# A change to a kernel

A Trainium2 kernel in Tile. Each change is traced through the code before it is run; then its result is given, and at the end why.

## The inputs

From the reference program:

~~~python
D_MODEL = 4096
BATCH = 1
SEQ = 256
DEPTH = 1
D_MIX = D_MODEL
RWKV_W = D_MIX // 2
CONV_W = D_MIX - RWKV_W
HEAD_SIZE = 64
N_HEADS = RWKV_W // HEAD_SIZE
LORA_W = 96
LORA_A = 96
CONV_K = 31
NORM_EPS = 1e-6
LN_EPS = 1e-5
GN_EPS = 1e-5 * HEAD_SIZE
SHIFT_COLS = 3 * RWKV_W + LORA_W + LORA_A
IN_COLS = SHIFT_COLS + RWKV_W + 2 * CONV_W + CONV_W
kernel_name = "hybrid_rwkv7_conformer_parallel"
_first_inputs = setup_inputs
_narrow_inputs = setup_inputs
~~~

The reference program's inputs, by name, type and shape:

~~~text
x: float32 [1, 256, 4096]
norm_pre_g: float32 [4096]
w_in: float32 [4096, 14528]
mu_shift: float32 [6336]
w0: float32 [2048]
w_lora_up: float32 [96, 2048]
a0: float32 [2048]
a_lora_up: float32 [96, 2048]
k_k: float32 [2048]
k_a: float32 [2048]
r_k: float32 [32, 64]
lnx_g: float32 [2048]
lnx_b: float32 [2048]
conv_w: float32 [31, 2048]
conv_b: float32 [2048]
cln_g: float32 [2048]
cln_b: float32 [2048]
w_pw2: float32 [2048, 2048]
b_pw2: float32 [2048]
w_out: float32 [4096, 4096]
norm_post_g: float32 [4096]
~~~

## The kernel

This version passes the check below. Parts that the changes do not touch are left out, as marked.

~~~python
from contextlib import ExitStack
import numpy as np
import concourse.bass as bass
import concourse.tile as tile
from concourse import mybir
from concourse._compat import with_exitstack
F32 = mybir.dt.float32
F32R = mybir.dt.float32r
AF = mybir.ActivationFunctionType
ALU = mybir.AluOpType
AX = mybir.AxisListType
PSUM = bass.MemoryType.PSUM
DRAM = bass.MemoryType.DRAM
P = 128
T = 256
D = 4096
W = 2048
NK = D // P
LORA = 96
CK = 31
CH = 32
NCH = T // CH
BN = 512
KC = 2
COL = dict(r=0, k=2048, v=4096, low=6144, g=6336, gv=8384, gg=10432, gc=12480)
PT = 2
RL0 = (BN + 2 * LORA) // 2
WARM = 8
SLACK = 0.0
CREDIT = 1500.0
HI_LEAD, LO_LEAD = 4, 3
APART = 4
X_EVERY = 8
MANUAL = {mybir.EngineType.PE, mybir.EngineType.DVE, mybir.EngineType.Activation}
DECAY = float(np.exp(-0.5))
PV = {}
_o = 0
for _n, _w in (("mu", 48), ("w0", 16), ("a0", 16), ("k_k", 16), ("k_a", 16),
               ("r_k", 16), ("lnx_g", 16), ("lnx_b", 16), ("conv_b", 16), ("cln_g", 16),
               ("cln_b", 16), ("conv_w", 16 * CK)):
    PV[_n] = (_o, _o + _w)
    _o += _w
PV_N = _o
CS = {}
_o = 0
for _n, _w in (("ident", 128), ("mask", 128), ("mean", 128), ("rst", NCH * (CH + 1)),
               ("bones", 128), ("eye", 16 * CH)):
    CS[_n] = (_o, _o + _w)
    _o += _w
CS_N = _o
def constants():
    c = np.zeros((P, CS_N), np.float32)
    p = np.arange(P)
    a, b = CS["ident"]
    c[:, a:b] = np.eye(P)
    a, b = CS["mask"]
    s = (p % CH)[:, None]
    j = np.arange(CH)[None, :]
    c[:, a:b] = np.concatenate([j >= s, j > s, j > s, j >= s], axis=1)
    a, b = CS["bones"]
    c[:, a:b] = (p[:, None] // 64) == (p[None, :] // 64)
    a, b = CS["mean"]
    c[:, a:b] = 1.0 / W
    a, b = CS["rst"]
    c[:, a:b] = (np.arange(NCH * (CH + 1)) % (CH + 1) != 0)[None, :]
    a, b = CS["eye"]
    l = np.arange(16)[None, :, None] % 8
    k = np.arange(CH)[None, None, :]
    c[:, a:b] = (k == 4 * l + (p // 32)[:, None, None]).reshape(P, 16 * CH)
    return c
class Meter:
    def __init__(self, eng, cost):
        self.eng = eng
        self.cost = cost
        self.ns = 0.0
    def __getattr__(self, name):
        f = getattr(self.eng, name)
        def g(*args, **kw):
            self.ns += self.cost(name, args, kw)
            return f(*args, **kw)
        return g
def _free(ap):
    n = 1
    for d in ap.shape[1:]:
        n *= d
    return n
def dve_cost(name, args, kw):
    n = _free(kw["in_"] if "in_" in kw else (kw["out"] if "out" in kw else args[0]))
    if name == "reciprocal":
        return 6.3 * n + 70
    if name in ("memset", "tensor_copy"):
        return 0.53 * n + 70
    if name == "scalar_tensor_tensor":
        return 1.04 * n + 130
    return 1.04 * n + 70
_table = [None]
def act_cost(name, args, kw):
    t = kw["func"]
    ns = 0.0
    if t not in (AF.Copy, AF.Identity, AF.Square) and t != _table[0]:
        _table[0] = t
        ns = 1290.0
    ap = sum(not isinstance(kw.get(k, 1.0), float) for k in ("scale", "bias"))
    return 0.84 * _free(kw["out"]) + 90 + 93 * ap + ns
def pe_cost(name, args, kw):
    n = _free(args[0])
    if name == "transpose":
        return 55.0
    if args[1].dtype == F32R:
        return 0.417 * n + 3.0
    return max(1.69 * n, 80.0) if args[1].shape[0] == P else 45.0
class Side:
    def __init__(self, meters, turn):
        self.turn = turn
        self.lanes = {}
        self.meters = meters
        self.base = [-1e9] * len(meters)
    def add(self, lane, gen):
        self.lanes.setdefault(lane, []).append(gen)
    def one(self, lane):
        q = self.lanes.get(lane)
        while q:
            r = next(q[0], "end")
            if r == "end":
                q.pop(0)
                continue
            return r
        return "wait"
    def step(self):
        self.turn()
        pe = self.meters[-1].ns
        for i, m in enumerate(self.meters[:-1]):
            self.base[i] = max(self.base[i], pe - m.ns - CREDIT)
        room = lambda: all(m.ns + b < pe + SLACK for m, b in zip(self.meters[:-1], self.base))
        lanes = sorted(self.lanes)
        while lanes and room():
            lanes = [l for l in lanes if room() and self.one(l) == 0]
    def drain(self, cond):
        while cond():
            self.turn()
            if all([self.one(l) == "wait" for l in sorted(self.lanes)]):
                assert not cond()
    def busy(self):
        return any(self.lanes.values())
@with_exitstack
def hybrid(ctx: ExitStack, tc, a, out):
# ... lines 147 to 149 left out
    vec = Meter(nc.vector, dve_cost)
    pe = Meter(nc.tensor, pe_cost)
    one = ctx.enter_context(tc.tile_pool(name="one", bufs=1))
    wp = ctx.enter_context(tc.tile_pool(name="wp", bufs=3))
    xp = ctx.enter_context(tc.tile_pool(name="xp", bufs=1))
    cvp = ctx.enter_context(tc.tile_pool(name="cvp", bufs=1))
    ptp = ctx.enter_context(tc.tile_pool(name="ptp", bufs=2))
    dr = ctx.enter_context(tc.tile_pool(name="dr", bufs=1, space=DRAM))
    ps_acc = ctx.enter_context(tc.tile_pool(name="ps_acc", bufs=4, space=PSUM))
    ps_tp = ctx.enter_context(tc.tile_pool(name="ps_tp", bufs=2, space=PSUM))
    ps_ch = ctx.enter_context(tc.tile_pool(name="ps_ch", bufs=1, space=PSUM))
    c_dr = dr.tile([4, P, 2, 512], F32, name="c_dr")
    y_dr = dr.tile([8, P, 512], F32, name="y_dr")
    sgc_dr = dr.tile([4, P, 1024], F32, name="sgc_dr")
    rec_dr = dr.tile([2, NCH, P, 4, 4, P], F32, name="rec_dr")
    bv_dr = dr.tile([8, P, 512], F32, name="bv_dr")
    n_dr = dr.tile([8, 4, 8, CH, CH], F32, name="n_dr")
    x_dr = dr.tile([8, 4, 8, CH, CH], F32, name="x_dr")
    cst = one.tile([P, CS["bones"][0]], F32, name="cst")
    pv = one.tile([P, PV_N], F32, name="pv")
    mlow = one.tile([LORA, 2], F32, name="mlow")
    def cs(n):
        return cst[:, CS[n][0]:CS[n][1]]
    def par(n, i):
        return pv[:, PV[n][0] + i:PV[n][0] + i + 1]
    omu = one.tile([P, 48], F32, name="omu")
    oka = one.tile([P, 16], F32, name="oka")
    omlow = one.tile([LORA, 2], F32, name="omlow")
    eps = one.tile([P, 3], F32, name="eps")
    rstd = one.tile([P, 2], F32, name="rstd")
    ss2 = one.tile([P, 2, D // BN], F32, name="ss2")
    lowh = one.tile([LORA, 2, T], F32R, name="lowh")
    lowl = one.tile([LORA, 2, T], F32R, name="lowl")
    bones = one.tile([P, P], F32R, name="bones")
    csum = one.tile([P, T], F32, name="csum")
    ident = cs("ident")
    def load_params():
        nc.sync.dma_start(out=cst, in_=a["cst"][:, 0:CS["bones"][0]])
        rw["bones"] = rw["pool"].tile([P, P], F32, name="c_sq", bufs=1)
        nc.sync.dma_start(out=rw["bones"], in_=a["cst"][:, CS["bones"][0]:CS["bones"][1]])
        nc.sync.dma_start(out=pv, in_=a["pv"])
        nc.sync.dma_start(out=mlow, in_=a["mlow"])
    def derive_params():
        hi_of(bones, rw["bones"])
        mu0, mu1 = PV["mu"]
        vec.tensor_scalar(out=omu, in0=pv[:, mu0:mu1], scalar1=-1.0, scalar2=1.0, op0=ALU.mult, op1=ALU.add)
        k0, k1 = PV["k_a"]
        vec.tensor_scalar(out=oka, in0=pv[:, k0:k1], scalar1=-1.0, scalar2=1.0, op0=ALU.mult, op1=ALU.add)
        vec.tensor_scalar(out=omlow, in0=mlow, scalar1=-1.0, scalar2=1.0, op0=ALU.mult, op1=ALU.add)
    def turn():
        tpn[0] -= tpf[0]
        tpf[0] = 0
    side = Side((vec, sca, pe), turn)
    st = {}
    rw = {}
# ... lines 205 to 207 left out
    def tp_get(shape):
        tpn[0] += 1
        return ps_tp.tile(shape, F32, name="tp")
    def tp_put():
        tpf[0] += 1
    ptn = [0]
    def pt_get(shape):
        ptn[0] += 1
        return ptp.tile(shape, F32, name="pt")
    def pt_put():
        ptn[0] -= 1
    def pt_wait():
        while ptn[0] >= PT:
            yield "wait"
    def tp_wait():
        while tpn[0] >= 2:
            yield "wait"
    def hi_of(hi, src):
        act(out=hi, in_=src, func=AF.Copy)
    def lo_of(lo, src, hi):
        vec.tensor_tensor(out=lo, in0=src, in1=hi.bitcast(F32), op=ALU.subtract)
    xT_v = a["xT"].rearrange("(kt p) t -> p kt t", p=P)
    xk_v = a["x"].rearrange("(tt p) d -> p tt d", p=P)
    XTAG = ["c_ar", "c_q", "c_bkt", "c_uv"]
    def x_load(i):
        if i < 4:
            st["xc"] = rw["pool"].tile([P, 4, T + 1], F32, name=XTAG[i], bufs=1)
        elif i % 2 == 0:
            st["xc"] = rw["pool"].tile([P, 8, T + 1], F32, name="c_st", bufs=2)
        o = 4 * (i % 2) if i > 3 else 0
        t = st["xc"][:, o:o + 4, :]
        if i == 0:
            for k in range(KC):
                (nc.sync if k else nc.scalar).dma_start(out=t[:, k, :], in_=xT_v[:, k, :])
                load(0, k)
            for k in range(KC):
                load(1, k)
            nc.sync.dma_start(out=t[:, KC:4, :], in_=xT_v[:, KC:4, :])
        else:
            nc.sync.dma_start(out=t, in_=xT_v[:, 4 * i:4 * i + 4, :])
        st["xr", i] = t
    def x_hi(kt):
        act(out=st["lh"][:, kt, :], in_=st["xr", kt // 4][:, kt % 4, 0:T], func=AF.Identity, scale=st["xr", kt // 4][:, kt % 4, T:T + 1])
    def x_lo(kt):
        vec.scalar_tensor_tensor(out=st["ll"][:, kt, :], in0=st["xr", kt // 4][:, kt % 4, 0:T], scalar=st["xr", kt // 4][:, kt % 4, T:T + 1],
                                 in1=st["lh"][:, kt, :].bitcast(F32), op0=ALU.mult, op1=ALU.subtract)
    def x_rows(i):
        t = rw["pool"].tile([P, D // 4], F32, name=("c_y", "t_bk")[i % 2], bufs=1)
        nc.sync.dma_start(out=t, in_=xk_v[:, i // 4, (i % 4) * (D // 4):(i % 4 + 1) * (D // 4)])
        st["xs", i] = t
    def x_sq(i):
        t = st["xs", i]
        act(out=t, in_=t, func=AF.Square, accum_out=ss2[:, i // 4, i % 4:i % 4 + 1])
    def job_rstd():
        s1 = one.tile([P, 2], F32, name="s1")
        vec.tensor_reduce(out=s1, in_=ss2[:, :, 0:4], axis=AX.X, op=ALU.add)
        yield
        act(out=s1, in_=s1, func=AF.Sqrt, scale=1.0 / D, bias=eps[:, 0:1])
        yield
        vec.reciprocal(out=rstd, in_=s1)
        st["rstd"] = True
        yield
    def job_low(pl):
        lowT = rw["pool"].tile([LORA, 2, T], F32, name="t_0", bufs=1)
        yield from tp_wait()
        tp = tp_get([P, 2, T])
        for i in range(2):
            for tt in range(2):
                pe.transpose(tp[0:LORA, i, tt * P:(tt + 1) * P], pl[:, tt, i * LORA:(i + 1) * LORA], ident)
        yield
        for i in range(2):
            act(out=lowT[:, i, :], in_=tp[0:LORA, i, :], func=AF.Identity, scale=omlow[:, i:i + 1])
        yield
        for i in range(2):
# ... lines 282 to 291 left out
        yield
        rw["low"] = True
    MUO = dict(r=0, k=16, v=32)
    def transposes(tp, src, half):
        for q in range(2):
            for tt in range(2):
                c0 = (half * 2 + q) * P
                pe.transpose(tp[:, q, tt * P:(tt + 1) * P], src[:, tt, c0:c0 + P], ident)
    def job_shift(kind, g, pt):
        rp = rw["pool"]
        for half in range(2):
            u = 2 * g + half
            while u >= 2 and not rw.get(("prepd", u - 2)):
                yield "wait"
            dst = rp.tile([P, 2 * T], F32, name="s_" + kind, bufs=2)
# ... lines 307 to 312 left out
            for q in range(2):
                act(out=dv[:, q, :], in_=tp[:, q, :], func=AF.Identity, scale=omu[:, m + q:m + q + 1])
            yield
            for q in range(2):
                vec.scalar_tensor_tensor(out=dv[:, q, 1:], in0=tp[:, q, 0:T - 1], scalar=par("mu", m + q),
                                         in1=dv[:, q, 1:], op0=ALU.mult, op1=ALU.add)
            tp_put()
# ... lines 320 to 323 left out
    HS = [slice(0, 64), slice(64, 128)]
    BS = [slice(0, 32), slice(64, 96)]
    KS = [slice(32, 64), slice(96, 128)]
    VR = (BS, KS)
    UR = (KS, BS)
    DIAG = ((0, 0), (1, 1), (1, 0), (0, 1))
    C1 = CH + 1
    def e2(x):
        return x.rearrange("p (g e) t -> p g e t", e=2)
    def c3(x):
        return x[:, 0:512].rearrange("p (c t) -> p c t", t=CH)
    def hold(t):
        vec.memset(t, 0.0)
    def crossed(out, in_):
        nc.gpsimd.dma_start(out=out[HS[0]], in_=in_[HS[0]])
        for q in range(2):
            nc.gpsimd.dma_start(out=out[HS[1], q * T:(q + 1) * T], in_=in_[HS[1], (1 - q) * T:(2 - q) * T])
    def head_sums(src, tag):
        rp = rw["pool"]
        hi = rp.tile([P, 512], F32R, name="t_1", bufs=1)
        hi_of(hi, src)
        yield
        lo = rp.tile([P, 512], F32R, name=tag, bufs=1)
# ... lines 347 to 350 left out
        sums = tp_get([P, 512])
        pe.matmul(sums, bones, hi, start=True, stop=False)
        pe.matmul(sums, bones, lo, start=False, stop=True)
        yield
        return sums
    def job_prep(u):
        rp = rw["pool"]
        lw = rp.tile([LORA, 2, T], F32, name="t_bk", bufs=1)
# ... lines 359 to 364 left out
        lwh = rp.tile([LORA, 2, T], F32R, name="t_0", bufs=1)
        lwl = rp.tile([LORA, 2, T], F32R, name="t_1", bufs=1)
# ... lines 367 to 370 left out
        sw = rp.tile([P, 16, C1], F32, name="t_sw", bufs=1)
        vec.memset(sw[:, :, 0:1], 0.0)
        av = rp.tile([P, 512], F32, name="t_a", bufs=1)
        for i in range(2):
            yield from tp_wait()
            z = tp_get([P, 2, T])
            for q in range(2):
                qc = slice(q * P, (q + 1) * P)
                pe.matmul(z[:, q, :], lwh[:, i, qc], lowh[:, i, :], start=True, stop=False)
                pe.matmul(z[:, q, :], lwh[:, i, qc], lowl[:, i, :], start=False, stop=False)
                pe.matmul(z[:, q, :], lwl[:, i, qc], lowh[:, i, :], start=False, stop=True)
            yield
            for q in range(2):
                if i == 0:
                    act(out=sw[:, q * 8:(q + 1) * 8, 1:C1], in_=z[:, q, :].rearrange("p (c t) -> p c t", t=CH),
                        func=AF.Sigmoid, bias=par("w0", u * 2 + q))
                else:
                    act(out=av[:, q * T:(q + 1) * T], in_=z[:, q, :], func=AF.Sigmoid, bias=par("a0", u * 2 + q))
            tp_put()
        yield
        pi_ = rp.tile([P, 16, C1], F32, name="t_pi", bufs=1)
        for q in range(2):
            vec.tensor_tensor_scan(out=pi_[:, q * 8:(q + 1) * 8, :].rearrange("p c t -> p (c t)"),
                                   data0=cs("rst"),
                                   data1=sw[:, q * 8:(q + 1) * 8, :].rearrange("p c t -> p (c t)"),
                                   initial=0.0, op0=ALU.mult, op1=ALU.add)
            yield 0
        while not all((k, u) in rw for k in "krv"):
            yield "wait"
        ks, rs, vs = (rw[(k, u)] for k in "krv")
        ksv = ks.rearrange("p (q t) -> p q t", q=2)
        rsv = rs.rearrange("p (q t) -> p q t", q=2)
        t0 = rp.tile([P, 512], F32, name="t_0", bufs=1)
        t0v = t0.rearrange("p (q t) -> p q t", q=2)
        for q in range(2):
            act(out=t0v[:, q, :], in_=ksv[:, q, :], func=AF.Square, scale=par("k_k", u * 2 + q))
        yield
        pt_ = rp.tile([P, 16, C1], F32, name="t_sw", bufs=1)
        act(out=pt_, in_=pi_, func=AF.Exp, scale=-DECAY)
        yield
        act(out=pi_, in_=pi_, func=AF.Exp, scale=DECAY)
        sp = yield from head_sums(t0, "t_bk")
        t1 = rp.tile([P, 512], F32, name="t_1", bufs=1)
        act(out=t1, in_=sp, func=AF.Sqrt)
        tp_put()
        yield
        vec.tensor_scalar(out=t1, in0=t1, scalar1=1e-12, scalar2=None, op0=ALU.max)
        for q in range(4):
            vec.reciprocal(out=t1[:, q * P:(q + 1) * P], in_=t1[:, q * P:(q + 1) * P])
            yield 0
        kkn = rp.tile([P, 512], F32, name="t_0", bufs=1)
        for q in range(2):
            vec.scalar_tensor_tensor(out=kkn[:, q * T:(q + 1) * T], in0=ksv[:, q, :], scalar=par("k_k", u * 2 + q),
                                     in1=t1[:, q * T:(q + 1) * T], op0=ALU.mult, op1=ALU.mult)
            yield 0
        qd, un = u // 4, u % 4
        if un == 0:
            rw["quad", qd] = dict(pc=rp.tile([P, 4, 16], F32, name="c_pc", bufs=2))
        pc = rw["quad", qd]["pc"][:, un]
        ar = rp.tile([P, 16, 64], F32, name="c_ar", bufs=1)
        qs = rp.tile([P, 2, NCH, 64], F32, name="c_q", bufs=1)
        bkt = rp.tile([P, NCH, 2, 64], F32, name="c_bkt", bufs=1)
        uv = rp.tile([P, NCH, 2, 64], F32, name="c_uv", bufs=1)
        bk = rp.tile([P, NCH, 2, 64], F32, name="t_bk", bufs=1)
        ar4 = ar.rearrange("p (g e) (x t) -> p g (e x) t", e=2, x=2)
        bk8 = bk.rearrange("p (g e) q (x t) -> p g (e q x) t", e=2, x=2)
        vec.tensor_tensor(out=ar4[:, :, 1:3], in0=e2(c3(kkn)), in1=e2(pt_[:, :, 0:CH]), op=ALU.mult)
        yield 0
        kh = rp.tile([P, 512], F32, name="t_1", bufs=1)
        for q in range(2):
            act(out=kh[:, q * T:(q + 1) * T], in_=av[:, q * T:(q + 1) * T], func=AF.Identity,
                scale=par("k_a", u * 2 + q), bias=oka[:, u * 2 + q:u * 2 + q + 1])
        vec.tensor_tensor(out=ar4[:, :, 0::3], in0=e2(c3(rs)), in1=e2(pt_[:, :, 1:C1]), op=ALU.mult)
        yield 0
        for q in range(2):
            nc.gpsimd.dma_start(out=rec_dr[qd, :, :, un, 0, q * 64:q * 64 + 64].rearrange("c p x -> p c x"), in_=ar[:, q * 8:q * 8 + 8, :])
        vec.tensor_tensor(out=kkn, in0=kkn, in1=av, op=ALU.mult)
        yield 0
        for q in range(2):
            qc = slice(q * 8, q * 8 + 8)
            vec.tensor_tensor(out=bk8[:, :, 2 * q + 1:2 * q + 5:3], in0=e2(c3(kkn)[:, qc]), in1=e2(pi_[:, qc, 1:C1]), op=ALU.mult)
        yield
        vec.tensor_tensor(out=kh, in0=kh, in1=ks, op=ALU.mult)
        yield 0
        for q in range(2):
            qc = slice(q * 8, q * 8 + 8)
            vec.tensor_tensor(out=bk8[:, :, 2 * q:2 * q + 6:5], in0=e2(c3(kh)[:, qc]), in1=e2(pi_[:, qc, 1:C1]), op=ALU.mult)
        yield 0
        vec.tensor_copy(out=pc, in_=pt_[:, :, CH])
        yield
        bq = rp.tile([P, 512], F32, name="t_0", bufs=1)
        while tpn[0] > 0:
            yield "wait"
        qp = [tp_get([P, NCH, 64]) for _ in range(2)]
        for c in range(NCH):
            for q, h in DIAG:
                pe.matmul(qp[h][HS[q], c, :], bk[HS[h], c, q, :], ar[HS[h], q * 8 + c, :], start=True, stop=True)
        for q in range(2):
            vec.scalar_tensor_tensor(out=bq[:, q * T:(q + 1) * T], in0=rsv[:, q, :], scalar=par("r_k", u * 2 + q),
                                     in1=kh[:, q * T:(q + 1) * T], op0=ALU.mult, op1=ALU.mult)
        yield
        for h in range(2):
            vec.tensor_tensor(out=e2(qs[:, h]), in0=e2(qp[h]),
                              in1=cs("mask").rearrange("p (e j) -> p e j", e=2).unsqueeze(1).broadcast_to([P, 4, 2, 64]), op=ALU.mult)
            tp_put()
            yield 0
        for y in range(4):
            x = y % 2
            nc.gpsimd.dma_start(out=n_dr[u, y].rearrange("(h g) k j -> k h g j", h=2),
                                in_=qs[y * CH:(y + 1) * CH, :, 1 - x::2, x * CH:(x + 1) * CH])
        rw[("n", u)] = True
        for h in range(2):
            nc.gpsimd.dma_start(out=rec_dr[qd, :, :, un, 1, h * 64:h * 64 + 64].rearrange("c p x -> p c x"), in_=qs[:, h])
        bp = yield from head_sums(bq, "t_sw")
        bv = rp.tile([P, 512], F32, name="c_bv", bufs=1)
        vec.tensor_tensor(out=bv, in0=bp, in1=vs[:, 0:512], op=ALU.mult)
        crossed(bv_dr[u], bv)
        tp_put()
        yield
        for b in range(2):
            yield from tp_wait()
            t = tp_get([P, 4, P])
            for i in range(4):
                pe.transpose(t[:, i, :], bk[:, 4 * b + i].rearrange("p q x -> p (q x)"), ident)
            yield
            act(out=bkt[:, 4 * b:4 * b + 4], in_=t.rearrange("p c (h x) -> p c h x", h=2), func=AF.Copy)
            tp_put()
        for q in range(2):
            act(out=bk[:, 0:4, q, :].rearrange("p g (e t) -> p g e t", e=2), in_=e2(c3(vs)[:, q * 8:q * 8 + 8]), func=AF.Copy)
        yield
        yield from tp_wait()
        t = tp_get([P, 4, P])
        for i in range(4):
            pe.transpose(t[:, i, :], bk[:, i].rearrange("p q x -> p (q x)"), ident)
        yield
        for e in range(2):
            act(out=uv[:, e::2], in_=t.rearrange("p c (h x) -> p c h x", h=2), func=AF.Copy)
        tp_put()
        for i, t in ((2, bkt), (3, uv)):
            nc.gpsimd.dma_start(out=rec_dr[qd, :, :, un, i].rearrange("c p x -> p c x"), in_=t.rearrange("p c h x -> p c (h x)"))
        rw[("prepd", u)] = True
        yield
    def job_inv(pr):
        rp = rw["pool"]
        while ("n", 2 * pr + 1) not in rw or (pr > 1 and not rw.get(("done", pr // 2 - 1))):
            yield "wait"
        xi = rp.tile([P, 2, 8, CH], F32, name="t_x", bufs=1)
# ... lines 518 to 521 left out
        nt = rp.tile([P, 2, CH, CH], F32, name="c_y", bufs=1)
# ... lines 523 to 529 left out
        for k in range(CH - 1):
            l, m = k // 4 + 1, CH - 1 - k
            tm = rp.tile([P, 2, 8, CH], F32, name="c_sq", bufs=1)
            vec.tensor_tensor(out=tm[:, :, 0:l, 0:m], in0=xi[:, :, 0:l, k:k + 1].broadcast_to([P, 2, l, m]),
                              in1=nt[:, :, k:k + 1, k + 1:].broadcast_to([P, 2, l, m]), op=ALU.mult)
            yield 0
            vec.tensor_tensor(out=xi[:, :, 0:l, k + 1:], in0=xi[:, :, 0:l, k + 1:], in1=tm[:, :, 0:l, 0:m], op=ALU.subtract)
# ... lines 537 to 543 left out
        if pr % 2 == 0:
            quad["x"] = rp.tile([P, 4, 8, CH], F32, name="c_x", bufs=1)
        xt = quad["x"][:, pr % 2 * 2:pr % 2 * 2 + 2]
        for y in range(4):
            for un in range(2):
                for h in range(2):
                    nc.gpsimd.dma_start(out=xt[y * CH:(y + 1) * CH, un, h * 4:h * 4 + 4],
                                        in_=x_dr[2 * pr + un, y ^ (2 * h), h * 4:h * 4 + 4].rearrange("g i j -> i g j"))
        for _ in range(15):
# ... lines 553 to 555 left out
    def job_chain(qd):
# ... lines 557 to 559 left out
        d = rw.pop(("quad", qd))
        pc, xt = d["pc"], d["xt"]
        ys = rp.tile([P, 4, 4, 2, 64], F32, name="c_y", bufs=1)
        S = pz = ry = None
        RX, RD = slice(0, 64), slice(64, 128)
        UN = range(4)
        recs = {}
        def fetch(c, half):
            if c < NCH:
                if half == 0:
                    recs[c] = rp.tile([P, 4, 4, 2, 64], F32, name="c_st", bufs=2)
                un = slice(2 * half, 2 * half + 2)
                hold(recs[c][:, 2 * half, 0, 0, 0:1])
                nc.gpsimd.dma_start(out=recs[c][:, un].rearrange("p n i h x -> p (n i h x)"), in_=rec_dr[qd, c, :, un].rearrange("p n i x -> p (n i x)"))
        def swap(x):
            return x.rearrange("p b n x -> p n b x")
        def outputs(c):
            for rows in (slice(0, P),) if c % 2 == 0 else KS:
                vec.tensor_tensor(out=ys[rows, c // 2], in0=swap(pz[rows, :, :, RX]), in1=ry[rows], op=ALU.add)
        for _ in range(8):
            yield
        for half in range(2):
            fetch(0, half)
            yield
            yield
        for _ in range(5):
            yield
        for c in range(NCH):
            vr, ur = VR[c % 2], UR[c % 2]
            ar, qs, bkt, uv = (recs[c][:, :, i] for i in range(4))
            if c > 0:
                outputs(c - 1)
                Sn = rp.tile([P, 4, 2, 64], F32, name="c_s", bufs=2)
                dec = pc[:, :, c - 1::8].unsqueeze(3).broadcast_to([P, 4, 2, 64])
                if S is None:
                    vec.tensor_tensor(out=Sn, in0=swap(pz[:, :, :, RD]), in1=dec, op=ALU.mult)
                else:
                    vec.tensor_tensor(out=Sn, in0=swap(pz[:, :, :, RD]), in1=S, op=ALU.add)
                    vec.tensor_tensor(out=Sn, in0=Sn, in1=dec, op=ALU.mult)
                S = Sn
                yield
                fetch(c + 1, 0)
                yield
                fetch(c + 1, 1)
            else:
                fetch(1, 0)
            pz = ps_ch.tile([P, 2, 4, P], F32, name="pz")
            for n in UN:
                for q, h in DIAG:
                    pe.matmul(pz[HS[q ^ h], h, n, RX], qs[vr[q], n, h, :], uv[vr[q], n, h, :], start=n == 0, stop=S is None and n == 3)
            for n in UN if S is not None else ():
                for q, h in DIAG:
                    pe.matmul(pz[HS[q ^ h], h, n, RX], ar[HS[h], n, q, :], S[HS[h], n, q, :], start=False, stop=n == 3)
            if c == 0:
                fetch(1, 1)
            yield
            ry = rp.tile([P, 4, 2, 64], F32, name="t_x", bufs=1)
            act(out=ry, in_=swap(pz[:, :, :, RX]), func=AF.Copy)
            yield
            for n in UN:
                for q, h in DIAG:
                    pe.matmul(pz[ur[q], h, n, RX], xt[ur[q ^ h], n, h * 4 + c // 2, :], ry[ur[q ^ h], n, h, :], start=True, stop=True)
            yield
            act(out=uv[ur[0]], in_=swap(pz[ur[0], :, :, RX]), func=AF.Copy, scale=-1.0)
            vec.tensor_scalar(out=uv[ur[1]], in0=swap(pz[ur[1], :, :, RX]), scalar1=-1.0, scalar2=None, op0=ALU.mult)
            yield
            for n in UN if c < NCH - 1 else ():
                for q, h in DIAG:
                    pe.matmul(pz[HS[h], q, n, RD], bkt[HS[q], n, h, :], uv[HS[q], n, h, :], start=True, stop=True)
            for n in UN:
                for q, h in DIAG:
                    ro, k0 = (KS, CH) if c % 2 else (HS, 0)
                    pe.matmul(pz[ro[q ^ h], h, n, RX], qs[ur[q], n, h, k0:], uv[ur[q], n, h, :], start=True, stop=True)
            yield
        outputs(NCH - 1)
        bvs = rp.tile([P, 4, 512], F32, name="c_st", bufs=2)
        for n in UN:
            nc.gpsimd.dma_start(out=bvs[:, n], in_=bv_dr[4 * qd + n])
        yield 0
        mv = rp.tile([P, 2, 32], F32, name="c_mv", bufs=1)
        mn, vr = mv[:, 0], mv[:, 1]
        y3 = ys.rearrange("p c n h x -> p (c n h) x")
        for b in range(4):
            sl = slice(b * 8, b * 8 + 8)
            vec.tensor_reduce(out=mn[:, sl], in_=y3[:, sl, :], axis=AX.X, op=ALU.add)
            yield 0
        vec.tensor_scalar(out=mn, in0=mn, scalar1=1.0 / 64, scalar2=None, op0=ALU.mult)
        for b in range(4):
            sl = slice(b * 8, b * 8 + 8)
            yb = y3[:, sl, :]
            vec.tensor_tensor(out=yb, in0=yb, in1=mn[:, sl].unsqueeze(2).broadcast_to([P, 8, 64]), op=ALU.subtract)
            yield
            yield
            sq = rp.tile([P, 8, 64], F32, name="c_sq", bufs=1)
            act(out=sq, in_=yb, func=AF.Square)
            yield
            vec.tensor_reduce(out=vr[:, sl], in_=sq, axis=AX.X, op=ALU.add)
            yield 0
        yield
        act(out=vr, in_=vr, func=AF.Sqrt, scale=1.0 / 64, bias=eps[:, 2:3])
        yield
        yield
        vec.reciprocal(out=vr, in_=vr)
        for b in range(4):
            sl = slice(b * 8, b * 8 + 8)
            yb = y3[:, sl, :]
            vec.tensor_tensor(out=yb, in0=yb, in1=vr[:, sl].unsqueeze(2).broadcast_to([P, 8, 64]), op=ALU.mult)
            yield 0
        yield
        for n in UN:
            u = 4 * qd + n
            yo = bvs[:, n].rearrange("p (c t) -> p c t", t=CH)
            yield from tp_wait()
            t = tp_get([P, 4, P])
            for i in range(4):
                pe.transpose(t[:, i, :], ys[:, i, n].rearrange("p h x -> p (h x)"), ident)
            yield
            for q in range(2):
                sl = slice(q * 8, q * 8 + 8)
                vec.scalar_tensor_tensor(out=yo[:, sl, :].rearrange("p (g e) t -> p g (e t)", e=2), in0=t[:, :, q * 64:q * 64 + 64],
                                         scalar=par("lnx_g", u * 2 + q), in1=yo[:, sl, :].rearrange("p (g e) t -> p g (e t)", e=2),
                                         op0=ALU.mult, op1=ALU.add)
            tp_put()
            crossed(y_dr[u], bvs[:, n])
        rw[("done", qd)] = True
        yield
    def job_conv(j, u):
        for half in range(2):
# ... lines 688 to 694 left out
            for q in range(2):
                up = cvp.tile([P, CK - 1 + T], F32, name="up", bufs=3)
                vec.memset(up[:, 0:CK - 1], 0.0)
                act(out=up[:, CK - 1:], in_=tp[:, q, :], func=AF.Copy)
                ups.append(up)
            tp_put()
            yield
            c0 = j * 4 + half * 2
            c = cvp.tile([P, 2, T], F32, name="cw", bufs=2)
            for q in range(2):
                ct = c0 + q
                vec.tensor_scalar(out=c[:, q, :], in0=ups[q][:, 0:T], scalar1=par("conv_w", ct * CK), scalar2=par("conv_b", ct),
                                  op0=ALU.mult, op1=ALU.add)
            yield 0
            for k in range(1, CK):
                for q in range(2):
                    ct = c0 + q
                    vec.scalar_tensor_tensor(out=c[:, q, :], in0=ups[q][:, k:k + T], scalar=par("conv_w", ct * CK + k),
                                             in1=c[:, q, :], op0=ALU.mult, op1=ALU.add)
                    yield 0
            if c0 == 0:
                vec.tensor_tensor(out=csum, in0=c[:, 0, :], in1=c[:, 1, :], op=ALU.add)
            else:
                for q in range(2):
                    vec.tensor_tensor(out=csum, in0=csum, in1=c[:, q, :], op=ALU.add)
            nc.gpsimd.dma_start(out=c_dr[j, :, half], in_=c.rearrange("p q t -> p (q t)"))
    def job_ln():
        yield from open_conv()
        cp = cv["pool"]
        c = cp.tile([P, 16, T], F32, name="c_c")
# ... lines 725 to 729 left out
        m = tp_get([P, T])
        pe.matmul(m, cs("mean"), csum, start=True, stop=True)
        yield
        for b in range(4):
            sl = c[:, 4 * b:4 * b + 4, :]
            vec.tensor_tensor(out=sl, in0=sl, in1=m.unsqueeze(1).broadcast_to([P, 4, T]), op=ALU.subtract)
            yield 0
        tp_put()
        yield
        s4 = cp.tile([P, 4, T], F32, name="ln_t", bufs=2)
        act(out=s4, in_=c[:, 0:4, :], func=AF.Square)
        for b in range(1, 4):
            sq = cp.tile([P, 4, T], F32, name="ln_q", bufs=1)
# ... lines 743 to 745 left out
            yield
        cv["sq"] = True
        vec.tensor_tensor(out=s4[:, 0:2, :], in0=s4[:, 0:2, :], in1=s4[:, 2:4, :], op=ALU.add)
        vec.tensor_tensor(out=csum, in0=s4[:, 0, :], in1=s4[:, 1, :], op=ALU.add)
# ... lines 750 to 752 left out
        m = tp_get([P, T])
        pe.matmul(m, cs("mean"), csum, start=True, stop=True)
        yield
        r = cp.tile([P, T], F32, name="ln_r", bufs=1)
# ... lines 757 to 763 left out
        chl = cp.tile([P, 2, 16, T], F32R, name="chl", bufs=1)
        st["ch"] = chl
        for b in range(4):
            sl = c[:, 4 * b:4 * b + 4, :]
            vec.tensor_tensor(out=sl, in0=sl, in1=r.unsqueeze(1).broadcast_to([P, 4, T]), op=ALU.mult)
            yield
            yield
            for i in range(4):
                ct = 4 * b + i
                act(out=c[:, ct, :], in_=c[:, ct, :], func=AF.Silu, scale=par("cln_g", ct), bias=par("cln_b", ct))
                yield
            hi_of(chl[:, 0, 4 * b:4 * b + 4, :], sl)
            yield
            yield
            lo_of(chl[:, 1, 4 * b:4 * b + 4, :], sl, chl[:, 0, 4 * b:4 * b + 4, :])
            cv["chk"] = 4 * b + 4
            yield
    def job_gate(j, sg):
        yield from open_conv()
        cp = cv["pool"]
        if j == 0:
            cv["m"] = cp.tile([P, 16, T], F32, name="c_m")
# ... lines 786 to 789 left out
        yl = cp.tile([P, 2, 2, T], F32, name="ln_q", bufs=1)
# ... lines 791 to 794 left out
        for half in range(2):
# ... lines 796 to 801 left out
            for q in range(2):
                ct = j * 4 + half * 2 + q
                vec.scalar_tensor_tensor(out=m[:, ct, :], in0=yl[:, half, q, :], scalar=par("lnx_b", ct), in1=tp[:, q, :],
                                         op0=ALU.add, op1=ALU.mult)
            tp_put()
            yield
    def job_mixr():
        st["mh"] = xp.tile([P, NK, T], F32R, name="lh")
        st["ml"] = xp.tile([P, NK, T], F32R, name="ll")
        for b in range(8):
            sl = slice(2 * b, 2 * b + 2)
            hi_of(st["mh"][:, sl, :], cv["m"][:, sl, :])
            yield
            lo_of(st["ml"][:, sl, :], cv["m"][:, sl, :], st["mh"][:, sl, :])
            cv["mix"].update((2 * b, 2 * b + 1))
            yield
# ... lines 818 to 847 left out
    def ev_r0(acc):
        yield from pt_wait()
        st["r0"] = pt_get([P, 2, BN])
        for tt in range(2):
            act(out=st["r0"][:, tt, 0:RL0], in_=acc[tt], func=AF.Copy, scale=rstd[:, tt:tt + 1])
            yield
    def ev_low(acc):
        yield from pt_wait()
        pl = pt_get([P, 2, 2 * LORA])
        for tt in range(2):
            act(out=st["r0"][:, tt, RL0:BN], in_=acc[tt][:, 0:BN - RL0], func=AF.Copy, scale=rstd[:, tt:tt + 1])
            act(out=pl[:, tt, :], in_=acc[tt][:, BN - RL0:RL0], func=AF.Copy, scale=rstd[:, tt:tt + 1])
            yield
        side.add("1", job_shift("r", 0, st["r0"]))
        side.add("1", job_low(pl))
    def ev_gc(j):
        def f(acc):
            yield from pt_wait()
            sg = pt_get([P, 2, BN])
            for tt in range(2):
                act(out=sg[:, tt, :], in_=acc[tt], func=AF.Silu, scale=rstd[:, tt:tt + 1])
                yield
            nc.gpsimd.dma_start(out=sgc_dr[j], in_=sg.rearrange("p a b -> p (a b)"))
            pt_put()
        return f
    def open_conv():
        while not rw.get(("done", 1)):
            yield "wait"
        if "pool" not in cv:
            for _ in range(5):
                yield
        if "pool" not in cv:
            rw["ctx"].close()
            cv["pool"] = ctx.enter_context(tc.tile_pool(name="cp", bufs=1))
    def ev_gg(j):
        def f(acc):
            yield from pt_wait()
            sg = pt_get([P, 2, BN])
            for tt in range(2):
                act(out=sg[:, tt, :], in_=acc[tt], func=AF.Sigmoid, scale=rstd[:, tt:tt + 1])
                yield
            cv["sg"] = sg
        return f
    def ev_gv(j):
        def f(acc):
            sg = cv["sg"]
            for tt in range(2):
                vec.scalar_tensor_tensor(out=sg[:, tt, :], in0=acc[tt], scalar=rstd[:, tt:tt + 1], in1=sg[:, tt, :],
                                         op0=ALU.mult, op1=ALU.mult)
                yield
            side.add("5", job_conv(j, sg))
            if j == 3:
                side.add("5", job_ln())
        return f
    def ev_g(j):
        def f(acc):
            yield from pt_wait()
            sg = pt_get([P, 2, BN])
            for tt in range(2):
                act(out=sg[:, tt, :], in_=acc[tt], func=AF.Silu, scale=rstd[:, tt:tt + 1])
                yield
            side.add("2", job_gate(j, sg))
            if j == 3:
                side.add("2", job_mixr())
        return f
    def pre_pw(j):
        cp = cv["pool"]
        sg = cp.tile([P, 2, BN], F32, name="ln_t", bufs=2)
        nc.gpsimd.dma_start(out=sg.rearrange("p a b -> p (a b)"), in_=sgc_dr[j])
        bb = cp.tile([P, BN], F32, name="bb", bufs=2)
        nc.gpsimd.dma_start(out=bb, in_=a["b_pw2"][0:1, j * BN:(j + 1) * BN].broadcast_to([P, BN]))
        cv["pw", j] = (sg, bb)
    def ev_pw(j):
        def f(acc):
            sg, bb = cv["pw", j]
            yield from pt_wait()
            yc = pt_get([P, 2, BN])
            for tt in range(2):
                vec.tensor_tensor(out=yc[:, tt, :], in0=acc[tt], in1=bb, op=ALU.add)
                vec.tensor_tensor(out=yc[:, tt, :], in0=yc[:, tt, :], in1=sg[:, tt, :], op=ALU.mult)
                yield
            side.add("2", job_mixc(j, yc))
        return f
    NB = D // BN
    def pre_out(j):
        cp = cv["pool"]
        gb = cp.tile([P, BN], F32, name="bb", bufs=2)
        nc.gpsimd.dma_start(out=gb, in_=a["norm_post_g"][0:1, j * BN:(j + 1) * BN].broadcast_to([P, BN]))
        cv["go", j] = gb
    def out_tile(j, acc, tt, mid=None):
        gb = cv["go", j]
        junk = tp_get([P, BN])
        act(out=junk, in_=acc[tt], func=AF.Square, accum_out=ss2[:, tt, j:j + 1])
        tp_put()
        if mid:
            mid()
        vec.tensor_tensor(out=cv["o"][:, tt, j * BN:(j + 1) * BN], in0=acc[tt], in1=gb, op=ALU.mult)
    def ev_out(j):
        def f(acc):
            if j == 0:
                cv["o"] = cv["pool"].tile([P, 2, D], F32, name="chl", bufs=1)
            if j == NB - 2:
                cv["xr"] = []
                for q in range(2):
                    t = cv["pool"].tile([P, D], F32, name="c_c" if q else "c_m")
# ... lines 953 to 961 left out
    def finish(tt, acc):
        s2 = one.tile([P, 1], F32, name="s2")
        r2 = one.tile([P, 1], F32, name="r2")
        def root():
            vec.tensor_reduce(out=s2, in_=ss2[:, tt], axis=AX.X, op=ALU.add)
            act(out=s2, in_=s2, func=AF.Sqrt, scale=1.0 / D, bias=eps[:, 0:1])
        out_tile(NB - 1, acc, tt, root)
        vec.reciprocal(out=r2, in_=s2)
# ... lines 970 to 976 left out
    blocks = []
    def add(w, cols, nk, lhs, ev, pre=None):
        blocks.append(dict(w=w, cols=cols, n=sum(n for _, n in cols), nk=nk, lhs=lhs, ev=ev, pre=pre))
    X = lambda: (st["lh"], st["ll"])
    CHL = lambda: (st["ch"][:, 0], st["ch"][:, 1])
    MX = lambda: (st["mh"], st["ml"])
# ... lines 983 to 1004 left out
    for bi, k0 in head + [(bi, k0) for bi, b in enumerate(blocks[2:], 2) for k0 in range(0, b["nk"], KC)]:
# ... lines 1006 to 1008 left out
    st["lh"] = xp.tile([P, NK, T], F32R, name="lh")
    st["ll"] = xp.tile([P, NK, T], F32R, name="ll")
    st["warm"] = one.tile([P, 1], F32, name="warm")
    rw["ctx"] = ExitStack()
    rw["pool"] = rw["ctx"].enter_context(tc.tile_pool(name="rp", bufs=1))
    raws, his, los = {}, {}, {}
    def load(i, kk=None):
        if i >= len(chunks):
            return
        bi, k0 = chunks[i]
        b = blocks[bi]
        t = raws[i] if kk else wp.tile([P, KC, b["n"]], F32, name="wr", bufs=4)
# ... lines 1021 to 1029 left out
    def w_hi(s):
# ... lines 1031 to 1035 left out
        if bi == len(blocks) - 1 and k in KEEP:
            pool, tag, n = KEEP[k]
            t = (cv["pool"] if pool else ptp).tile([P, 2, BN], F32R, name=tag, bufs=n)
            his[s], los[s] = t[:, 0], t[:, 1]
        else:
            his[s] = wp.tile([P, blocks[bi]["n"]], F32R, name="wh", bufs=5)
        hi_of(his[s], raws[i][:, kk, :])
    def w_lo(s):
        if s >= len(slots):
            return
        bi, k, i, kk = slots[s]
        if bi == 0:
            x_lo(k)
        if s not in los:
            los[s] = wp.tile([P, blocks[bi]["n"]], F32R, name="wl", bufs=5)
        lo_of(los[s], raws[i][:, kk, :], his[s])
    def mm(acc, tt, b, k, hi, lo, start, stop):
        lh, ll = b["lhs"]()
        ts = slice(tt * P, (tt + 1) * P)
        pe.matmul(acc[tt], lh[:, k, ts], hi, start=start, stop=False)
        pe.matmul(acc[tt], lh[:, k, ts], lo, start=False, stop=False)
        pe.matmul(acc[tt], ll[:, k, ts], hi, start=False, stop=stop)
    HOLD = 22
    KEEP = {22: (1, "ln_t", 2), 23: (1, "ln_t", 2), 24: (1, "ln_q", 1), 25: (0, "pt", 2), 26: (0, "pt", 2)}
    held = []
    HL, LL, RL = HI_LEAD, LO_LEAD, 5
    with tc.manual_schedule(engines=MANUAL):
        x_load(0)
        warm = ptp.tile([P, 512], mybir.dt.bfloat16, name="pt")
# ... lines 1065 to 1069 left out
        junk = ps_tp.tile([P, 512], F32, name="tp")
# ... lines 1071 to 1082 left out
        for s, (bi, k, i, kk) in enumerate(slots):
# ... lines 1084 to 1097 left out
            if k == 0:
                if b["pre"]:
                    b["pre"]()
                b["acc"] = [ps_acc.tile([P, b["n"]], F32, name="acc") for _ in range(2)]
# ... lines 1102 to 1136 left out
def kernel(**inputs):
# ... lines 1138 to 1142 left out
    for n, v in arrays.items():
        aps[n] = nc.dram_tensor("in_" + n, v.shape, mybir.dt.from_np(v.dtype), kind="ExternalInput").ap()
    out = nc.dram_tensor("out_0", (T, D), F32, kind="ExternalOutput").ap()
# ... lines 1146 to 1151 left out
    def cols(v):
        return v.reshape(-1, P).T
# ... lines 1154 to 1166 left out
~~~

## The check

Each version is built for the chip and then run in the instruction-level simulator with its race detector on. The run must end, and the outputs must be finite and agree with the reference within bounds. A version can fail by a data race, a semaphore race, a deadlock, NaN or inf, wrong values, a read of memory that it has not written, or a refusal by the build. The simulator fills memory that was never written with NaN and refuses most reads of bytes that still belong to an earlier tile. Tile gives a tile its slot at its first write; tiles of one tag take their slots in the order in which the code first writes them, while other ready work may be reordered; a deadlock over slots is found when the kernel is built.

## Change 1, to the kernel above

~~~diff
--- before.py
+++ after.py
@@ -56,7 +56,7 @@
     a, b = CS["mask"]
     s = (p % CH)[:, None]
     j = np.arange(CH)[None, :]
-    c[:, a:b] = np.concatenate([j >= s, j > s, j > s, j >= s], axis=1)
+    c[:, a:b] = np.concatenate([j >= s, j > s, j >= s, j > s], axis=1)
     a, b = CS["bones"]
     c[:, a:b] = (p[:, None] // 64) == (p[None, :] // 64)
     a, b = CS["mean"]
@@ -327,7 +327,10 @@
     VR = (BS, KS)
     UR = (KS, BS)
     DIAG = ((0, 0), (1, 1), (1, 0), (0, 1))
+    BKX = [[slice(2 * q, 2 * q + 6, 5) for q in range(2)], [slice(2 * q + 1, 2 * q + 5, 3) for q in range(2)]]
     C1 = CH + 1
+    def side_of(u):
+        return u // 2 % 2
     def e2(x):
         return x.rearrange("p (g e) t -> p g e t", e=2)
     def c3(x):
@@ -434,13 +437,15 @@
         bk = rp.tile([P, NCH, 2, 64], F32, name="t_bk", bufs=1)
         ar4 = ar.rearrange("p (g e) (x t) -> p g (e x) t", e=2, x=2)
         bk8 = bk.rearrange("p (g e) q (x t) -> p g (e q x) t", e=2, x=2)
-        vec.tensor_tensor(out=ar4[:, :, 1:3], in0=e2(c3(kkn)), in1=e2(pt_[:, :, 0:CH]), op=ALU.mult)
+        sd = side_of(u)
+        inner, outer = slice(1, 3), slice(0, 4, 3)
+        vec.tensor_tensor(out=ar4[:, :, outer if sd else inner], in0=e2(c3(kkn)), in1=e2(pt_[:, :, 0:CH]), op=ALU.mult)
         yield 0
         kh = rp.tile([P, 512], F32, name="t_1", bufs=1)
         for q in range(2):
             act(out=kh[:, q * T:(q + 1) * T], in_=av[:, q * T:(q + 1) * T], func=AF.Identity,
                 scale=par("k_a", u * 2 + q), bias=oka[:, u * 2 + q:u * 2 + q + 1])
-        vec.tensor_tensor(out=ar4[:, :, 0::3], in0=e2(c3(rs)), in1=e2(pt_[:, :, 1:C1]), op=ALU.mult)
+        vec.tensor_tensor(out=ar4[:, :, inner if sd else outer], in0=e2(c3(rs)), in1=e2(pt_[:, :, 1:C1]), op=ALU.mult)
         yield 0
         for q in range(2):
             nc.gpsimd.dma_start(out=rec_dr[qd, :, :, un, 0, q * 64:q * 64 + 64].rearrange("c p x -> p c x"), in_=ar[:, q * 8:q * 8 + 8, :])
@@ -448,13 +453,13 @@
         yield 0
         for q in range(2):
             qc = slice(q * 8, q * 8 + 8)
-            vec.tensor_tensor(out=bk8[:, :, 2 * q + 1:2 * q + 5:3], in0=e2(c3(kkn)[:, qc]), in1=e2(pi_[:, qc, 1:C1]), op=ALU.mult)
+            vec.tensor_tensor(out=bk8[:, :, BKX[1 - sd][q]], in0=e2(c3(kkn)[:, qc]), in1=e2(pi_[:, qc, 1:C1]), op=ALU.mult)
         yield
         vec.tensor_tensor(out=kh, in0=kh, in1=ks, op=ALU.mult)
         yield 0
         for q in range(2):
             qc = slice(q * 8, q * 8 + 8)
-            vec.tensor_tensor(out=bk8[:, :, 2 * q:2 * q + 6:5], in0=e2(c3(kh)[:, qc]), in1=e2(pi_[:, qc, 1:C1]), op=ALU.mult)
+            vec.tensor_tensor(out=bk8[:, :, BKX[sd][q]], in0=e2(c3(kh)[:, qc]), in1=e2(pi_[:, qc, 1:C1]), op=ALU.mult)
         yield 0
         vec.tensor_copy(out=pc, in_=pt_[:, :, CH])
         yield
@@ -470,14 +475,15 @@
                                      in1=kh[:, q * T:(q + 1) * T], op0=ALU.mult, op1=ALU.mult)
         yield
         for h in range(2):
-            vec.tensor_tensor(out=e2(qs[:, h]), in0=e2(qp[h]),
-                              in1=cs("mask").rearrange("p (e j) -> p e j", e=2).unsqueeze(1).broadcast_to([P, 4, 2, 64]), op=ALU.mult)
+            for e in range(2):
+                vec.tensor_tensor(out=qs[:, h, e::2], in0=qp[h][:, e::2],
+                                  in1=cs("mask")[:, CH * (e ^ sd):CH * (e ^ sd) + 64].unsqueeze(1).broadcast_to([P, 4, 64]), op=ALU.mult)
             tp_put()
             yield 0
         for y in range(4):
             x = y % 2
             nc.gpsimd.dma_start(out=n_dr[u, y].rearrange("(h g) k j -> k h g j", h=2),
-                                in_=qs[y * CH:(y + 1) * CH, :, 1 - x::2, x * CH:(x + 1) * CH])
+                                in_=qs[y * CH:(y + 1) * CH, :, (1 - x) ^ sd::2, x * CH:(x + 1) * CH])
         rw[("n", u)] = True
         for h in range(2):
             nc.gpsimd.dma_start(out=rec_dr[qd, :, :, un, 1, h * 64:h * 64 + 64].rearrange("c p x -> p c x"), in_=qs[:, h])
@@ -496,7 +502,12 @@
             act(out=bkt[:, 4 * b:4 * b + 4], in_=t.rearrange("p c (h x) -> p c h x", h=2), func=AF.Copy)
             tp_put()
         for q in range(2):
-            act(out=bk[:, 0:4, q, :].rearrange("p g (e t) -> p g e t", e=2), in_=e2(c3(vs)[:, q * 8:q * 8 + 8]), func=AF.Copy)
+            vq = c3(vs)[:, q * 8:q * 8 + 8]
+            if sd == 0:
+                act(out=bk[:, 0:4, q, :].rearrange("p g (e t) -> p g e t", e=2), in_=e2(vq), func=AF.Copy)
+            else:
+                for e in range(2):
+                    act(out=bk[:, 0:4, q, CH * (1 - e):CH * (2 - e)], in_=vq[:, e::2], func=AF.Copy)
         yield
         yield from tp_wait()
         t = tp_get([P, 4, P])
@@ -563,6 +574,9 @@
         S = pz = ry = None
         RX, RD = slice(0, 64), slice(64, 128)
         UN = range(4)
+        SIDES = ((0, slice(0, 2)), (1, slice(2, 4)))
+        PAIRS = (0, 2, 1, 3)
+        HALVES = ((slice(0, 64),), (slice(0, 32), slice(32, 64)))
         recs = {}
         def fetch(c, half):
             if c < NCH:
@@ -574,8 +588,12 @@
         def swap(x):
             return x.rearrange("p b n x -> p n b x")
         def outputs(c):
-            for rows in (slice(0, P),) if c % 2 == 0 else KS:
-                vec.tensor_tensor(out=ys[rows, c // 2], in0=swap(pz[rows, :, :, RX]), in1=ry[rows], op=ALU.add)
+            if c % 2 == 0:
+                vec.tensor_tensor(out=ys[:, c // 2], in0=swap(pz[:, :, :, RX]), in1=ry, op=ALU.add)
+            else:
+                for sd, nn in SIDES:
+                    for rows in VR[1 - sd]:
+                        vec.tensor_tensor(out=ys[rows, c // 2, nn], in0=swap(pz[rows, :, nn, RX]), in1=ry[rows, nn], op=ALU.add)
         for _ in range(8):
             yield
         for half in range(2):
@@ -585,7 +603,7 @@
         for _ in range(5):
             yield
         for c in range(NCH):
-            vr, ur = VR[c % 2], UR[c % 2]
+            vrs, urs = ([R[(c + n // 2) % 2] for n in UN] for R in (VR, UR))
             ar, qs, bkt, uv = (recs[c][:, :, i] for i in range(4))
             if c > 0:
                 outputs(c - 1)
@@ -605,8 +623,9 @@
                 fetch(1, 0)
             pz = ps_ch.tile([P, 2, 4, P], F32, name="pz")
             for n in UN:
-                for q, h in DIAG:
-                    pe.matmul(pz[HS[q ^ h], h, n, RX], qs[vr[q], n, h, :], uv[vr[q], n, h, :], start=n == 0, stop=S is None and n == 3)
+                for o in HALVES[n // 2]:
+                    for q, h in DIAG:
+                        pe.matmul(pz[HS[q ^ h], h, n, RX][o], qs[vrs[n][q], n, h, o], uv[vrs[n][q], n, h, :], start=n == 0, stop=S is None and n == 3)
             for n in UN if S is not None else ():
                 for q, h in DIAG:
                     pe.matmul(pz[HS[q ^ h], h, n, RX], ar[HS[h], n, q, :], S[HS[h], n, q, :], start=False, stop=n == 3)
@@ -616,20 +635,23 @@
             ry = rp.tile([P, 4, 2, 64], F32, name="t_x", bufs=1)
             act(out=ry, in_=swap(pz[:, :, :, RX]), func=AF.Copy)
             yield
-            for n in UN:
+            for n in PAIRS:
+                ur = urs[n]
                 for q, h in DIAG:
                     pe.matmul(pz[ur[q], h, n, RX], xt[ur[q ^ h], n, h * 4 + c // 2, :], ry[ur[q ^ h], n, h, :], start=True, stop=True)
             yield
-            act(out=uv[ur[0]], in_=swap(pz[ur[0], :, :, RX]), func=AF.Copy, scale=-1.0)
-            vec.tensor_scalar(out=uv[ur[1]], in0=swap(pz[ur[1], :, :, RX]), scalar1=-1.0, scalar2=None, op0=ALU.mult)
+            for sd, nn in SIDES:
+                ur = urs[2 * sd]
+                act(out=uv[ur[0], nn], in_=swap(pz[ur[0], :, nn, RX]), func=AF.Copy, scale=-1.0)
+                vec.tensor_scalar(out=uv[ur[1], nn], in0=swap(pz[ur[1], :, nn, RX]), scalar1=-1.0, scalar2=None, op0=ALU.mult)
             yield
             for n in UN if c < NCH - 1 else ():
                 for q, h in DIAG:
                     pe.matmul(pz[HS[h], q, n, RD], bkt[HS[q], n, h, :], uv[HS[q], n, h, :], start=True, stop=True)
-            for n in UN:
+            for n in PAIRS:
+                ur, ro, k0 = urs[n], vrs[n], CH * ((c + n // 2) % 2)
                 for q, h in DIAG:
-                    ro, k0 = (KS, CH) if c % 2 else (HS, 0)
-                    pe.matmul(pz[ro[q ^ h], h, n, RX], qs[ur[q], n, h, k0:], uv[ur[q], n, h, :], start=True, stop=True)
+                    pe.matmul(pz[ro[q ^ h], h, n, RX], qs[ur[q], n, h, k0:k0 + CH], uv[ur[q], n, h, :], start=True, stop=True)
             yield
         outputs(NCH - 1)
         bvs = rp.tile([P, 4, 512], F32, name="c_st", bufs=2)
@@ -675,10 +697,13 @@
                 pe.transpose(t[:, i, :], ys[:, i, n].rearrange("p h x -> p (h x)"), ident)
             yield
             for q in range(2):
-                sl = slice(q * 8, q * 8 + 8)
-                vec.scalar_tensor_tensor(out=yo[:, sl, :].rearrange("p (g e) t -> p g (e t)", e=2), in0=t[:, :, q * 64:q * 64 + 64],
-                                         scalar=par("lnx_g", u * 2 + q), in1=yo[:, sl, :].rearrange("p (g e) t -> p g (e t)", e=2),
-                                         op0=ALU.mult, op1=ALU.add)
+                yq = yo[:, q * 8:q * 8 + 8, :]
+                if side_of(u) == 0:
+                    yq = [(yq.rearrange("p (g e) t -> p g (e t)", e=2), t[:, :, q * 64:q * 64 + 64])]
+                else:
+                    yq = [(yq[:, e::2], t[:, :, q * 64 + CH * (1 - e):q * 64 + CH * (2 - e)]) for e in range(2)]
+                for o, i in yq:
+                    vec.scalar_tensor_tensor(out=o, in0=i, scalar=par("lnx_g", u * 2 + q), in1=o, op0=ALU.mult, op1=ALU.add)
             tp_put()
             crossed(y_dr[u], bvs[:, n])
         rw[("done", qd)] = True
~~~

### Trace

1. Hunks in order.
- `constants`: mask becomes `[>=, >, >=, >]`.
- `BKX`, `side_of(u) = u // 2 % 2`: new index helpers.
- `ar4` writes: inner and outer slots swap when `sd` is 1.
- `bk8` writes: through `BKX[1 - sd]` and `BKX[sd]`.
- `qs` masking: two instructions per `h`, mask window at `CH * (e ^ sd)`.
- `n_dr` DMA: chunk parity `(1 - x) ^ sd`.
- v copy into `bk[:, 0:4]`: halves swapped for side 1.
- `job_chain`: `SIDES`, `PAIRS`, `HALVES`; `outputs` split by side; `vrs`, `urs` per unit.
- First matmul group into `pz` (pool `ps_ch`): split into 32-row halves for n = 2, 3.
- Solve matmuls in `PAIRS` order; `uv` negation per side.
- Last matmul group: always 32 output rows.
- `lnx_g` step: halves swapped for side 1.
No pool, tag or tile size changes.

2. Do the layouts in `job_prep` agree? With `u = 4 * qd + n`, `side_of(u)` equals `n // 2`. `ar4` slots are (e x) = 0..3. Side 0 puts kkn at 1, 2 and r at 0, 3: even chunks [r|k], odd [k|r]. Side 1 puts kkn at `slice(0, 4, 3)` = 0, 3: even [k|r], odd [r|k]. `BKX[0][q]` is the old kh slice and `BKX[1][q]` the old kkn slice, so side 0 is unchanged and side 1 trades them. All slots are still written. Side 1 in chunk c has the layout of side 0 in a chunk of the other parity, which is what `R[(c + n // 2) % 2]` selects.

3. Does the mask match? Window at 0 is columns 0:64 = [>=|>], the old even mask. Window at 32 is columns 32:96 = [>|>=], the old odd mask. The largest end is 96 of 128. For side 1, e = 0 takes the window at 32, matching [k|r]. `qs[:, h, e::2]` is [P, 4, 64], as are both inputs; only `qp[h]` is in PSUM.

4. `n_dr`: Python binds `(1 - x) ^ sd`. Side 0, x = 0: rows 0:32, odd chunks, columns 0:32, the kkn-kkn block. Side 1, x = 0: even chunks, where kkn sits at rows 0:32 and columns 0:32. x = 1 gives odd chunks, rows and columns 32:64. The load into `xt` keeps y parity (`y ^ (2 * h)`), and `xt[ur[q ^ h], n, h * 4 + c // 2]` for side 1, c = 0 reads `UR[1]` = BS, which holds even chunks. The middle of `job_inv` is left out. The v copy puts chunk e at `CH * (1 - e)`, so even chunks land in KS rows, equal to `VR[1]`. These agree.

5. Accumulation in the first group. `pz` is [128, 2, 4, 128] fp32, 4096 bytes, two banks, bank = h. Trip c = 0: n = 0 has `start=True`, with (q, h) covering bank 0 rows 0:64, bank 1 rows 0:64, bank 1 rows 64:128, bank 0 rows 64:128. By the Trainium skill, "PSUM — Partial Sum Buffer", this clears the bits of each bank on the quadrants written, all four here. n = 1, 2, 3 write disjoint columns `n * 128 : n * 128 + 64` without start, so they overwrite. The halves `[o]` name disjoint quadrants and each is written once. The later `ar`·`S` matmuls add where bits are set. The values close.

6. Do two row tiles now write one bank and quadrant at once? The same page states that TensorE writes from different row tiles of one tiling mode into one bank and quadrant collide and that software must synchronise them; Tile gives two TensorE instructions queue order only. In the passing code the first group always maps output (bank, rows) to one row tile across n: bank 0 rows 0:64 comes from `vr[0]` for every n. Now at c = 0, n = 1, (q, h) = (0, 0) uses rows `BS[0]` = 0:32 and writes bank 0 partitions 0:64. n = 2, o = 0:32, (0, 0) uses `KS[0]` = rows 32:64 and writes bank 0 partitions 0:32. Three matmuls lie between them and no semaphore. In order, n = 1 issues row tiles 0, 64, 64, 0 into (bank 0, quadrants 0-1), (1, 0-1), (1, 2-3), (0, 2-3); n = 2 first half issues row tiles 32, 96, 96, 32 into (0, quadrant 0), (1, 0), (1, 2), (0, 2). All four pairs share bank and quadrant with different row tiles.

7. Is the pair separated by anything? The n = 1 matmul has 32 rows and 64 output partitions, the n = 2 matmul 32 by 32: `HALVES` changes the tile size exactly at the side boundary. The measured collision is worded for row tiles of one tiling mode, so the change of mode is the candidate guard. The passing code has a related case: first group row tile 32 (odd c) followed by the 64-row `ar` matmuls starting at row 0, though those tiles overlap in rows. Inside n = 2 and n = 3 the row tile per (bank, quadrant) is constant. Whether a mode change orders the writes, the Trainium skill does not say. This stays open, with the split as evident guard.

8. Solve group, order 0, 2, 1, 3, all 32 by 32. At c = 0, n = 0 writes KS quadrants (1, 3) from row tiles 32, 96; n = 2 writes BS quadrants (0, 2) from row tiles 0, 64. Per (bank, quadrant): output `ur[q]`, bank h, row tile `ur[q ^ h]` is fixed per side, and sides use different quadrants. No shared quadrant arises. `ry` was copied out before, and `start=True` clears bits only.

9. Negation. At c = 0 ScalarE reads quadrant 1 (side 0) and quadrant 0 (side 1); VectorE reads 3 and 2. The engines stay in different quadrants, and `uv` rows written are `ur`, after the first group read `vr`.

10. Last group. Output `ro[q ^ h]` with `ro = vrs[n]`, `k0 = CH * parity`: parity 0 has r columns 0:32 and rows BS, parity 1 columns 32:64 and rows KS. Sides use different quadrants, one row tile each. For c < NCH - 1 it follows the 64 by 64 RD matmuls, again a different tile size, as odd c already was in the passing code.

11. `outputs` for even c reads all 128 rows of `pz`. The last group now writes only `vr` rows; the `ur` rows hold the solve result, written in this `pz` tile, finite. `ry` is whole. So `ys` is fully written, with junk in `ur` rows. Odd c overwrites `VR[1 - sd]`: side 0 KS, side 1 parity (c + 1) % 2 = 0, BS. Those are the junk rows of the even chunk. `outputs(c - 1)` runs before `pz` is rebound. For side 1 the even chunk lies in KS, and after the transpose e = 0 reads columns `q * 64 + 32 : q * 64 + 64`, as coded. Inputs of `outputs` have one SBUF operand.

12. Weighing. Index layouts, masks, written-bits and initialisation all close. The one open point is steps 6 and 7: the n = 1 to n = 2 boundary of the first group, where row tiles 0 and 32 write bank 0 quadrant 0 with only queue order. The line meant to close it is `for o in HALVES[n // 2]`, which changes the tile size there. If that does not count as ordering, a PSUM bank conflict comes at chunk 0. The forecast leans to a pass, since within each group every same-size pair keeps one row tile per bank and quadrant.

Verdict before the run: it passes the check (chance of passing: 62 in 100).

### Result

The version passed the check. It also gave the right result on a Trainium2 chip.

## Why change 1 passed

A near version failed with a data race:

~~~text
PsumBankConflict: PSUM bank conflict (core 0): PE WRITE(pz_6906) and the earlier PE WRITE(pz_6906) both use PSUM bank 6, partitions 0-31, and nothing orders them: the earlier instruction is PE instruction #3161 and engine PE is only synchronized with PE instructions through #3126. PSUM collision: two Tensor Engine matmuls from different row tiles (stationary operands at SBUF partitions 0 and 32, tiling mode 32x64) write the same PSUM bank quadrant (partitions 0-63 and 0-63) without ordering. The PE array runs different row tiles of one tiling mode concurrently; on trn2 this is NRT error 1004 (PSUM_COLLISION) at 4 or more fp32 columns per matmul and silently wrong sums at 1-2 columns.
[cut]
~~~

From that version to this one:

~~~diff
--- before.py
+++ after.py
@@ -577,4 +577,5 @@
         SIDES = ((0, slice(0, 2)), (1, slice(2, 4)))
         PAIRS = (0, 2, 1, 3)
+        HALVES = ((slice(0, 64),), (slice(0, 32), slice(32, 64)))
         recs = {}
         def fetch(c, half):
@@ -623,6 +624,7 @@
             pz = ps_ch.tile([P, 2, 4, P], F32, name="pz")
             for n in UN:
-                for q, h in DIAG:
-                    pe.matmul(pz[HS[q ^ h], h, n, RX], qs[vrs[n][q], n, h, :], uv[vrs[n][q], n, h, :], start=n == 0, stop=S is None and n == 3)
+                for o in HALVES[n // 2]:
+                    for q, h in DIAG:
+                        pe.matmul(pz[HS[q ^ h], h, n, RX][o], qs[vrs[n][q], n, h, o], uv[vrs[n][q], n, h, :], start=n == 0, stop=S is None and n == 3)
             for n in UN if S is not None else ():
                 for q, h in DIAG:
~~~

The weakest place is the first matmul group into `pz`. The passing kernel used one `vr` for all n, so each bank and quadrant had a single row tile, and queue order was enough. The change takes rows from `vrs[n]`. At c = 0 and (q, h) = (0, 0), n = 0, 1 read rows 0:32 and n = 2, 3 read rows 32:64, all writing into bank h = 0, partitions 0:64.

The near version issued all four units as 32x64 matmuls. Its message names stationary operands at partitions 0 and 32, mode 32x64, outputs 0-63 and 0-63. The pair is likely a side-0 unit and n = 2, both at (0, 0).

The rule comes from the message: the array runs different row tiles of one tiling mode concurrently. The Trainium skill, "PSUM — Partial Sum Buffer", reports the collision with the same limit to one tiling mode. It does not say that a change of mode orders writes.

`for o in HALVES[n // 2]:` makes n = 2, 3 32x32, while n = 0, 1 stay 32x64. Within each mode of this group, every bank and quadrant keeps one row tile. The chip run gave the right result. One run does not establish that a mode change always orders writes.

The trace in hindsight. Steps 6 and 7 decided it. Step 6 found row tiles 0 and 32 meeting on one bank and quadrant at the side boundary. Step 7 named the `HALVES` size change as the guard.

Steps 5 and 6 are false in one detail: they swap the banks of the last two pairs of `DIAG`. With bank = h, (1, 0) writes rows 64:128 of bank 0 and (0, 1) those of bank 1, so the lists of step 6 should end in (0, 2-3), (1, 2-3) and in (0, 2), (1, 2). The coverage in step 5 and the conclusion of step 6, that all four pairs share a bank and quadrant with different row tiles, still hold. Step 11 and its row bookkeeping hold.

The pass and the near version's message settle step 7's doubt for the check: same mode conflicts, mixed modes do not. Step 4 rested partly on the left-out middle of `job_inv`; the correct values confirm it.

To carry over. When a change makes the stationary rows of a matmul depend on a loop index, list the row tile and tile size for each PSUM bank and quadrant in the group. Two different row tiles of one tiling mode on the same bank and quadrant, with only queue order between them, are a conflict.
